# Transformer block: top-k attention, gated convolution and 32-expert mixture

A Trainium2 kernel in Tile, and a series of changes to it. Each change is traced through the code, then its result is given.

The kernel scores keys, finds per-row top-256 thresholds with `topk`, runs attention and a gated convolution, routes tokens, and then streams 32 experts through 96 weight chunks. In the expert loop, iteration i loads chunk i+6 into the 16 `"er"` slots of `big` (or, for a chunk in `SPARE`, into pages of `sp`), splits chunk i+2 into high and low pages with `w_split`, and runs the matmuls of chunk i as `gate_up` or `down`. Activation makes the high parts, DVE (with some help from Pool) the low parts, and PE accumulates three products per operand pair in PSUM. PE is held to code order by `tc.manual_schedule`; slots, data dependencies and semaphores are handled by the framework, with each tag's slots given out in the code order of first writes. Expert outputs are scattered into `y_d`, or kept on chip by `keep` for the last three experts, before `second_norm` writes the output.

## The inputs

The reference program's inputs, by name, type and shape:

~~~text
x: float32 [1, 1024, 1024]
w_in: float32 [1, 1024, 4936]
gate_bias: float32 [1, 2048]
w_attn_up: float32 [1, 512, 1024]
w_conv_up: float32 [1, 512, 1024]
conv_w: float32 [1, 3, 512]
w_out: float32 [1, 1024, 1024]
ln1_g: float32 [1, 1024]
ln1_b: float32 [1, 1024]
router_group_w: float32 [1, 1024, 4]
router_group_b: float32 [1, 4]
router_expert_w: float32 [1, 4, 1024, 8]
router_expert_b: float32 [1, 4, 8]
w_gate_e: float32 [1, 32, 1024, 512]
w_up_e: float32 [1, 32, 1024, 512]
w_down_e: float32 [1, 32, 512, 1024]
ln2_g: float32 [1, 1024]
ln2_b: float32 [1, 1024]
~~~

## The kernel

This version passes the check below. Parts that the changes do not touch are left out, as marked.

~~~python
import math
from contextlib import ExitStack, contextmanager
import numpy as np
import concourse.bass as bass
import concourse.tile as tile
from concourse import mybir
F32 = mybir.dt.float32
F32R = mybir.dt.float32r
I16 = mybir.dt.int16
U16 = mybir.dt.uint16
I32 = mybir.dt.int32
AF = mybir.ActivationFunctionType
OP = mybir.AluOpType
AX = mybir.AxisListType
P = 128
S = 1024
D = 1024
KT = D // P
NB = S // P
NH = 8
HD = 64
NE = 32
DE = 512
TOPK = 256
LN_EPS = 1e-5
ALPHA = 2.0 ** 0.25
NEG = -1.0e30
NOVF = 15
QUOTA = {"w": 5, "c": 8, "a": 3, "g": 3}
LATE = 20000
AHEAD = 2
BATCH = 6
SPARE = (5, 6, 11)
SPAGES = 8
PREFETCH = 6
FINE = 10
ORDER = (2, 3, 6, 7, 0, 1, 4, 5)
EARLY_OUT = 5
OUT_STEP = 2
SIG = 2
ATH = 1
ROWS_AT = (0, 4)
HOLD = 50
NSQ = 2
OHB = 8
SQT = "g"
E1 = 1
MEMS = 1
G0 = 2
LO0 = 2
ATAG = "c"
OUT_AT = 3
NT = 3
LAST = 4
DVE_NORM = ()
POOL_NORM = ()
FAST = ()
FINISH = {}
LAG = 3
EARLY_FIN = False
ACT_SUB = True
YTAG = {29: "aa", 30: "ac", 31: "cw"}
MINFILL = 400.
MINFILL0 = 500.
FILLEND = 32
ET = mybir.EngineType
def build(tc, I, out):
    nc = tc.nc
    es = ExitStack()
    PSUM = bass.MemoryType.PSUM
    const = es.enter_context(tc.tile_pool(name="const", bufs=1))
    dram = es.enter_context(tc.tile_pool(name="dram", bufs=1, space=bass.MemoryType.DRAM))
    ot_d = dram.tile([P, 4, S], F32, name="ot_d")
    qn_d = dram.tile([S, 512], F32, name="qn_d")
    ga_d = dram.tile([8, P, S], F32, name="ga_d")
    gc_d = dram.tile([8, P, S], F32, name="gc_d")
    h1_d = dram.tile([S, D], F32, name="h1_d")
    y_d = dram.tile([S, D], F32, name="y_d")
    def iota(shape, pattern, base, mult, name, pool=None):
        t = (pool or const).tile(shape, F32, name=name)
        nc.gpsimd.iota(t, pattern=pattern, base=base, channel_multiplier=mult,
                       allow_small_or_imprecise_dtypes=True)
        return t
    bias01 = const.tile([P, 2 * P], F32, name="bias01")
    diff = bias01[:, P:]
    nc.gpsimd.iota(diff, pattern=[[1, P]], base=0, channel_multiplier=-1, allow_small_or_imprecise_dtypes=True)
    identr = const.tile([P, P], F32R, name="identr")
# ... lines 88 to 91 left out
    wis = const.tile([P, NB, 8], F32, name="wis")
    big = es.enter_context(tc.tile_pool(name="big", bufs=16))
    pg = es.enter_context(tc.tile_pool(name="pg", bufs=1))
    def page(name, shape=(P, 1024), dt=F32, tag="w"):
        return pg.tile(list(shape), dt, name=name, tag=tag, bufs=QUOTA[tag])
    def prio(offset):
        @contextmanager
        def g():
            tc.cur_priority += offset
            yield
            tc.cur_priority -= offset
        return g()
    def slot(name, shape=(P, 1024), dt=F32R):
        return big.tile(list(shape), dt, name=name, tag="er")
    def part(name, shape, tag, bufs, dt=F32, pool=None):
        return (pool or kv).tile(list(shape), dt, name=name, tag=tag, bufs=bufs)
    exps = {}
    def split(src, hi, lo, hi_eng="act", lo_eng="dve"):
        if hi_eng == "act":
            exps["last"] = nc.scalar.activation(hi, src, AF.Copy).ins
        else:
            nc.vector.tensor_copy(hi, src)
        eng = nc.vector if lo_eng == "dve" else nc.gpsimd
        i = eng.tensor_tensor(lo, src, hi.bitcast(F32), op=OP.subtract)
        if lo_eng == "dve":
            exps["lo"] = i.ins
    def load_split(src, r, h, l, lo_eng="dve"):
        nc.sync.dma_start(r, src)
        split(r, h, l, lo_eng=lo_eng)
    def mm3(ps, sh, sl, mh, ml, start, stop):
        nc.tensor.matmul(ps, sh, mh, start=start, stop=False)
        nc.tensor.matmul(ps, sh, ml, start=False, stop=False)
        return nc.tensor.matmul(ps, sl, mh, start=False, stop=stop).ins
    dp = ExitStack()
    ps = dp.enter_context(tc.tile_pool(name="ps", bufs=2, space=PSUM))
    def psf(name, shape=(P, 512), tag="f", dt=F32):
        return ps.tile(list(shape), dt, name=name, tag=tag, bufs={"f": 2, "l": 3, "tr": 2, "pv": 1}[tag])
    d0 = ExitStack()
    kv = d0.enter_context(tc.tile_pool(name="kv", bufs=1))
    def load_pair(name, i, cols, tag, w, rtag="w"):
        r = page("wr", [P, 2, cols], tag=rtag)
        h = page("wh", [P, 2, cols], F32R, tag)
        l = page("wl", [P, 2, cols], F32R, tag)
        load_split(I[name][:, 2 * i:2 * i + 2], r, h, l)
        w[0].extend((h[:, 0], h[:, 1]))
        w[1].extend((l[:, 0], l[:, 1]))
# ... lines 138 to 148 left out
    cosb = const.tile([P, NB, 16], F32, name="cosb")
    nc.sync.dma_start(cosb, I["rope"][0])
    sinb = const.tile([P, NB, 16], F32, name="sinb")
    nc.sync.dma_start(sinb, I["rope"][1])
    gbias = const.tile([P, 16], F32, name="gbias")
    nc.sync.dma_start(gbias, I["gate_bias"])
    cw = const.tile([P, 4, 3], F32, name="cw")
    nc.sync.dma_start(cw, I["conv_w"])
    kT = kv.tile([P, 4, S], F32R, name="kT")
    kiT = [page("kiT", dt=F32R, tag="g") for _ in range(2)]
    vhl = kv.tile([P, NB, 2, P], F32R, name="vhl")
    def load_nat(name, cols, tags):
        w = [], []
        for i in range(4):
            load_pair(name, i, cols, tags[i], w, "wg"[i % 2])
        return w
    def proj_nat(w, cols, t):
        p = psf("pj")
        for k in range(KT):
            mm3(p[:, :cols], xh[k][:, t * P:(t + 1) * P], xl[k][:, t * P:(t + 1) * P], w[0][k], w[1][k],
                k == 0, k == KT - 1)
        return p
    def rope(n, t, heads):
        c = cosb[:, t, :][:, None, :].to_broadcast([P, heads, 16])
        s0 = sinb[:, t, 0:8][:, None, :].to_broadcast([P, heads, 8])
        s1 = sinb[:, t, 8:16][:, None, :].to_broadcast([P, heads, 8])
        a = kv.tile([P, 8, 16], F32, name="ropea", tag="ropea", bufs=1)
        b = kv.tile([P, 8, 16], F32, name="ropeb", tag="ropeb", bufs=1)
        a, b = a[:, :heads], b[:, :heads]
        nc.gpsimd.tensor_tensor(b[:, :, 0:8], n[:, :, 8:16], s0, op=OP.mult)
        nc.gpsimd.tensor_tensor(b[:, :, 8:16], n[:, :, 0:8], s1, op=OP.mult)
        nc.gpsimd.tensor_tensor(a, n[:, :, 0:16], c, op=OP.mult)
        nc.gpsimd.tensor_tensor(n[:, :, 0:16], a, b, op=OP.add)
    def stack(n, flip=0):
        st = page("st", [P, NH, 2, HD], F32R, "a")
        n3 = n.rearrange("p (h d) -> p h d", h=NH)
        for a, h0, h1 in ((0, 0, NH - flip), (1, NH - flip, NH)):
            if h1 > h0:
                nc.vector.tensor_copy(st[:, h0:h1, a], n3[:, h0:h1])
                nc.gpsimd.tensor_tensor(st[:, h0:h1, 1 - a], n3[:, h0:h1], st[:, h0:h1, a].bitcast(F32),
                                        op=OP.subtract)
        return st
    def stack_T(st, qT, half):
        tr = psf("tr", (P, 4, P), "tr", F32R)
        for h in range(4):
            nc.tensor.transpose(tr[:, h], st[:, 4 * half + h].rearrange("p a d -> p (a d)"), identr)
        nc.scalar.activation(qT[:, 4 * half:4 * half + 4], tr, AF.Copy)
# ... lines 196 to 222 left out
    for t in range(2, NB):
        p = proj_nat(w, 512, t)
        qn = part("qn", [P, 512], "u", 2)
        nc.scalar.activation(qn, p, AF.Copy)
        rope(qn.rearrange("p (h d) -> p h d", h=NH), t, NH)
        st = stack(qn)
        qT = page("qiT", [P, NH, P], F32R, "a")
        for half in range(2):
            stack_T(st, qT, half)
        L = (t + 1) * P
        sc = kv.tile([P, L], F32, name=f"score{t}")
        score[t] = sc
        for h in range(NH):
            for n0 in range(0, L, 512):
                n1 = min(L, n0 + 512)
                a = psf("sc", tag="l")[:, :n1 - n0]
                nc.tensor.matmul(a, qT[:, h], kiT[0][:, n0:n1], start=True, stop=False)
                nc.tensor.matmul(a, qT[:, h], kiT[1][:, n0:n1], start=False, stop=True)
                rl = part("rl", [P, 512], "ah", 2)[:, :n1 - n0]
                nc.scalar.activation(rl, a, AF.Relu)
                if h == 0:
                    nc.vector.tensor_scalar(sc[:, n0:n1], rl, wis[:, t, 0:1], 0.0, op0=OP.mult, op1=OP.add)
                else:
                    nc.vector.scalar_tensor_tensor(sc[:, n0:n1], rl, wis[:, t, h:h + 1], sc[:, n0:n1],
                                                   op0=OP.mult, op1=OP.add)
        nc.vector.tensor_tensor(sc[:, L - P:L], sc[:, L - P:L], bias01[:, P:], op=OP.add)
    w = load_nat("w_q", 512, "cccc")
    for t in range(NB):
        p = proj_nat(w, 512, t)
        qn = part("qn", [P, 512], "u", 2)
        nc.scalar.activation(qn, p, AF.Copy)
        rope(qn.rearrange("p (h d) -> p h d", h=NH), t, NH)
        nc.sync.dma_start(qn_d[t * P:(t + 1) * P, :], qn)
    junk = part("junk", [P, S], "pt", 4, U16)
    keys = kv.tile([P, 18 * P], U16, name="keys")
    def topk(blocks):
        ng = len(blocks)
        V = nc.vector
        def tmp(name, dt=F32):
            return const.tile([P, ng], dt, name=f"{name}{blocks[0]}")
        cnt, acc, neg, sg, off, need = [tmp(n) for n in ("cnt", "acc", "neg", "sg", "off", "need")]
        hi, lo, msk = [tmp(n, I32) for n in ("thi", "tlo", "msk")]
        L = [(t + 1) * P for t in blocks]
        key = [keys[:, sum(L[:i]):sum(L[:i + 1])] for i in range(ng)]
        def count(op, dt, c, o):
            for i in range(ng):
                V.tensor_scalar(junk[:, :L[i]], key[i].bitcast(dt), c[:, i:i + 1], None, op0=op, op1=OP.add,
                                accum_out=o[:, i:i + 1])
        def descend(name, base, dt, above=None):
            c = tmp(name)
            V.memset(c, base + 32768.0)
            for bit in range(15, -1, -1):
                count(OP.is_ge, dt, c, cnt)
                if above is not None:
                    V.tensor_tensor(cnt, cnt, above, op=OP.add)
                step = float(1 << bit)
                V.tensor_scalar(acc, cnt, TOPK - 0.5, step, op0=OP.is_ge, op1=OP.mult)
                V.scalar_tensor_tensor(c, acc, -step / 2 if bit else -1.0, c, op0=OP.add, op1=OP.add)
            return c
        for i, t in enumerate(blocks):
            h = score[t].bitcast(I16)[:, 1::2]
            m = junk[:, :L[i]].bitcast(I16)
            V.tensor_scalar(m, h, 0.0, 32767.0, op0=OP.is_lt, op1=OP.mult)
            V.tensor_tensor(key[i].bitcast(I16), h, m, op=OP.bitwise_xor)
        th = descend("th", -32768.0, I16)
        above = tmp("above")
        count(OP.is_gt, I16, th, above)
        V.tensor_scalar(neg, th, 0.0, None, op0=OP.is_lt)
        V.tensor_scalar(sg, neg, -2.0, 1.0, op0=OP.mult, op1=OP.add)
        V.tensor_scalar(off, neg, 65535.0, None, op0=OP.mult)
        for i, t in enumerate(blocks):
            low = score[t].bitcast(U16)[:, 0::2]
            V.tensor_scalar(junk[:, :L[i]], low, sg[:, i:i + 1], off[:, i:i + 1], op0=OP.mult, op1=OP.add)
            V.scalar_tensor_tensor(key[i], key[i].bitcast(I16), th[:, i:i + 1], junk[:, :L[i]], op0=OP.is_equal,
                                   op1=OP.mult)
        tl = descend("tl", 0.0, U16, above)
        V.tensor_copy(hi, th)
        V.tensor_scalar(msk, neg, 32767.0, None, op0=OP.mult)
        V.tensor_tensor(hi, hi, msk, op=OP.bitwise_xor)
        V.tensor_scalar(hi, hi, 16, None, op0=OP.logical_shift_left)
        V.tensor_tensor(tl, tl, sg, op=OP.mult)
        V.tensor_tensor(lo, tl, off, op=OP.add)
        V.tensor_tensor(hi, hi, lo, op=OP.bitwise_or)
        for i, t in enumerate(blocks):
            s = score[t]
            T = hi.bitcast(F32)[:, i:i + 1]
            jk, cm = junk[:, :L[i]], key[i]
            V.tensor_scalar(jk, s, T, None, op0=OP.is_gt, op1=OP.add, accum_out=cnt[:, i:i + 1])
            V.tensor_scalar(jk, s, T, None, op0=OP.is_equal)
            V.tensor_scalar(need[:, i:i + 1], cnt[:, i:i + 1], -1.0, float(TOPK), op0=OP.mult, op1=OP.add)
            V.tensor_tensor_scan(cm, jk, jk, 0.0, op0=OP.add, op1=OP.bypass)
            V.scalar_tensor_tensor(cm, cm, need[:, i:i + 1], jk, op0=OP.is_le, op1=OP.mult)
            V.scalar_tensor_tensor(s, s, T, cm, op0=OP.is_gt, op1=OP.add)
            nc.scalar.activation(s, s, AF.Copy, bias=NEG, scale=-NEG)
    def load_col(j, rtag="a"):
        r = page("cr", [P, KT, P], tag=rtag)
        h = page("ch", [P, KT, P], F32R)
        l = page("cl", [P, KT, P], F32R)
        load_split(I["w_ct"][j], r, h, l, "pool")
        return h, l
    def proj_col(j, use):
        h, l = load_col(j)
        for n in range(2):
            c = slice(n * 512, n * 512 + 512)
            p = psf("pc")
            for k in range(KT):
                mm3(p, h[:, k], l[:, k], xh[k][:, c], xl[k][:, c], k == 0, k == KT - 1)
            use(p, c)
    def load_up(name, j, late=False):
        w = page("uw", [P, 2, 4, P], F32R)
        r = page("ur", [P, 4, P], tag="a") if late else part("ur", [P, 4, P], "u", 2)
        load_split(I[name][j], r, w[:, 0], w[:, 1], "pool")
        return w
    convh, convl = [], []
    conv_y = {}
    def conv_in(i):
        cc = page("cc", tag="g")
        proj_col(3 * i, lambda p, c: nc.scalar.activation(cc[:, c], p, AF.Copy))
        proj_col(3 * i + 1, lambda p, c: nc.vector.tensor_tensor(cc[:, c], p, cc[:, c], op=OP.mult))
        y = page("y", tag="g")
        nc.vector.tensor_scalar(y, cc, cw[:, i, 2:3], None, op0=OP.mult)
        nc.vector.scalar_tensor_tensor(y[:, 1:], cc[:, :S - 1], cw[:, i, 1:2], y[:, 1:], op0=OP.mult, op1=OP.add)
        nc.vector.scalar_tensor_tensor(y[:, 2:], cc[:, :S - 2], cw[:, i, 0:1], y[:, 2:], op0=OP.mult, op1=OP.add)
        conv_y[i] = y
    def conv_out(i):
        y = conv_y[i]
        h = page("convh", dt=F32R, tag="c")
        l = page("convl", dt=F32R, tag="c")
        def gated(p, c):
            nc.vector.tensor_tensor(y[:, c], p, y[:, c], op=OP.mult)
            split(y[:, c], h[:, c], l[:, c], lo_eng="pool")
        proj_col(3 * i + 2, gated)
        convh.append(h)
        convl.append(l)
    def up_half(uw, xh, xl, n, p):
        for k in range(4):
            yield mm3(p, uw[:, 0, k], uw[:, 1, k], xh(k), xl(k), k == 0, k == 3)
    def gconv_tile(j):
        uw = load_up("w_cu", j)
        g = page("g", tag="g")
        proj_col(12 + j, lambda p, c: nc.scalar.activation(g[:, c], p, AF.Sigmoid, bias=gbias[:, 8 + j:9 + j],
                                                           scale=1.0))
        for n in range(2):
            c = slice(n * 512, n * 512 + 512)
            p = psf("pu")
            for _ in up_half(uw, lambda k: convh[k][:, c], lambda k: convl[k][:, c], n, p):
                pass
            nc.vector.tensor_tensor(g[:, c], p, g[:, c], op=OP.mult)
        nc.sync.dma_start(gc_d[j], g)
# ... lines 372 to 386 left out
    def load_att(i, c, h, l, tag):
        load_split(ot_d[:, 2 * i:2 * i + 2, c], page("ar", [P, 2, 512], tag=tag)[:, :, :c.stop - c.start], h, l)
# ... lines 389 to 418 left out
    def att_query(b):
        qn = part("aqn", [P, 512], "ah", 2)
        nc.sync.dma_start(qn, qn_d[b * P:(b + 1) * P, :])
        st = stack(qn, 4)
        qTs[b] = page("qT", [P, NH, P], F32R, "a")
        for half in range(2):
            yield 512
            stack_T(st, qTs[b], half)
    probs = {}
    def att_probs(b, hp):
        L = (b + 1) * P
# ... lines 430 to 454 left out
    def att_values(b, hp):
# ... lines 456 to 458 left out
        oT = oTs[b]
        pr = probs.pop((b, hp))
        o = psf("pv", (P, 256), "pv")
        halves = {}
        def products(k0, n):
            for i, w in enumerate(halves[k0]):
                if i:
                    yield 256 * n
                for kk in range(n):
                    k = k0 + kk
                    nc.tensor.matmul(o, vhl[:, k, g], w[:, kk].rearrange("p a q -> p (a q)"), start=k + i == 0,
                                     stop=k == b and i == 1)
        banks = [(k0, min(2, b + 1 - k0)) for k0 in range(0, b + 1, 2)]
        for i, (k0, n) in enumerate(banks):
            tr = psf("tr", (P, 2, 2, P), "tr")
            for kk in range(n):
                for a in range(2):
                    nc.tensor.transpose(tr[:, kk, a], pr[a][:, (k0 + kk) * P:(k0 + kk + 1) * P], ident)
            ph = part("ph", [P, 2, 2, P], "pt", 4, F32R)
            pl = part("pl", [P, 2, 2, P], "pt", 4, F32R)
            split(tr[:, :n], ph[:, :n], pl[:, :n])
            exps["ph"] = exps["last"]
            halves[k0] = ph, pl
            yield 256 * n
# ... lines 483 to 485 left out
        yield from products(*banks[-1])
        ob = part("ob", [HD, 256], "u", 2)
        nc.scalar.activation(ob, o[HD:P], AF.Copy)
        nc.vector.tensor_tensor(oT[0:HD, hp], o[0:HD, 0:P], ob[:, 0:P], op=OP.add)
        nc.vector.tensor_tensor(oT[HD:P, hp], o[0:HD, P:256], ob[:, P:256], op=OP.add)
        if hp == 3 and b < NB - 1:
            nc.sync.dma_start(ot_d[:, :, b * P:(b + 1) * P], oT)
        yield 256 * banks[-1][1]
    with prio(LATE):
        topk([2, 3, 4, 5])
        topk([6, 7])
    tensor_order = ExitStack()
    tensor_order.enter_context(tc.manual_schedule(engines={ET.PE}))
    units = [(b, hp) for b in range(NB) for hp in range(4)]
    fill = gattn()
    done = 0
    credit = 0.0
    weight = 0.0
    for i in range(FILLEND):
        const_w = MINFILL if i >= 8 else MINFILL0
        if i < len(units):
            L = (units[i][0] + 1) * P
# ... lines 508 to 514 left out
    for _ in att_query(0):
        pass
    for i in range(len(units) + AHEAD):
        gens = []
        if i == len(units) + ATH:
            ar = [page("ar", [P, 2, 512], tag=ATAG) for _ in range(2)]
            for k in range(2):
                nc.sync.dma_start(ar[k][:, :, :384], ot_d[:, 2 * k:2 * k + 2, 512:896])
        if i >= AHEAD:
            gens.append(att_values(*units[i - AHEAD]))
        if i % 4 == 0 and i // 4 + 1 < NB:
            gens.append(att_query(i // 4 + 1))
        if i < len(units):
            gens.append(att_probs(*units[i]))
        while gens:
            for gn in list(gens):
# ... lines 531 to 560 left out
    ovr = es.enter_context(tc.tile_pool(name="ovr", bufs=1, side="right"))
    sp = es.enter_context(tc.tile_pool(name="sp", bufs=SPAGES, side="right"))
    dr = ExitStack()
    rt = dr.enter_context(tc.tile_pool(name="rt", bufs=1, side="right"))
    wr = rt.tile([P, KT, 36], F32, name="wr")
    nc.sync.dma_start(wr, I["w_router"])
    rb = rt.tile([P, 36], F32, name="rb")
    nc.sync.dma_start(rb, I["b_router"].to_broadcast([P, 36]))
    lgt = rt.tile([P, NB, 36], F32, name="lgt")
    ones = rt.tile([P, P], F32, name="ones")
    nc.vector.memset(ones, 1.0)
    woh, wol = {}, {}
    def spage(name, dt=F32):
        return sp.tile([P, 1024], dt, name=name, tag="p")
    def load_out(i):
        if i in (2, 3, 6, 7):
            h, l = spage("woh", F32R), spage("wol", F32R)
        else:
            h = page("woh", dt=F32R, tag="w" if i in (4, 5) else "c")
            l = page("wol", dt=F32R, tag="w" if i in (4, 5) else "c")
        load_split(I["w_out"][:, i], page("wor", tag="c"), h, l)
        woh[i], wol[i] = h, l
    def norm_params(pool, i):
        g = pool("lng")
        nc.sync.dma_start(g, I["ln"][2 * i:2 * i + 1].to_broadcast([P, D]))
        b = pool("lnb")
        nc.sync.dma_start(b, I["ln"][2 * i + 1:2 * i + 2].to_broadcast([P, D]))
        return g, b
    def layer_norm(s, st, g, b, o, sq):
        nc.vector.tensor_scalar(st[:, 1:2], st[:, 0:1], -1.0 / D, None, op0=OP.mult)
        nc.scalar.activation(sq, s, AF.Square, bias=st[:, 1:2], scale=1.0, accum_out=st[:, 2:3])
        nc.vector.scalar_tensor_tensor(o, s, st[:, 1:2], g, op0=OP.add, op1=OP.mult)
        nc.vector.tensor_scalar(st[:, 3:4], st[:, 2:3], 1.0 / D, LN_EPS, op0=OP.mult, op1=OP.add)
        exps["sqrt"] = nc.scalar.activation(st[:, 4:5], st[:, 3:4], AF.Sqrt).ins
        nc.vector.reciprocal(st[:, 5:6], st[:, 4:5])
        for c in (slice(0, D // 2), slice(D // 2, D)):
            exps["h1"] = nc.vector.scalar_tensor_tensor(o[:, c], o[:, c], st[:, 5:6], b[:, c], op0=OP.mult,
                                                        op1=OP.add).ins
# ... lines 599 to 605 left out
    raw0 = [page("er", tag=t) for t in "wcc"] + [rt.tile([P, 1024], F32, name="er")]
# ... lines 607 to 612 left out
    upper = rt.tile([P, P], F32, name="upper")
    nc.gpsimd.iota(upper, pattern=[[1, P]], base=0, channel_multiplier=-1, allow_small_or_imprecise_dtypes=True)
    nc.vector.tensor_scalar(upper, upper, 0.0, None, op0=OP.is_gt)
    V = nc.vector
    gates = const.tile([P, 2, NB], F32, name="gates")
    M = [ovr.tile([P, NB, NE], F32, name=f"M{k}") for k in range(2)]
    R = [rt.tile([P, NB, 2, NE], F32, name=f"R{k}") for k in range(2)]
    msum = rt.tile([P, NB, NE], F32, name="msum")
    mpre = rt.tile([P, NB + 1, NE], F32, name="mpre")
    pos = ovr.tile([P, 2, NB], F32, name="pos")
    V.memset(mpre[:, 0], 0.0)
    early = rt.tile([P, 2 * NE], F32, name="early")
    def choose(b0, b1, inline):
        n = b1 - b0
        bs = slice(b0, b1)
        def small(name, shape):
            return rt.tile([P] + list(shape), F32, name=f"{name}{b0}")
        def first_max(vals, m, name):
            mxv = small(name + "m", [n])
            V.tensor_reduce(mxv, vals, axis=AX.X, op=OP.max)
            eq = small(name + "q", [n, m])
            V.tensor_tensor(eq, vals, mxv[:, :, None].to_broadcast([P, n, m]), op=OP.is_equal)
            V.scalar_tensor_tensor(eq, eq, -64.0, iota32[:, :m][:, None, :].to_broadcast([P, n, m]), op0=OP.mult,
                                   op1=OP.add)
            ix = small(name + "i", [n])
            V.tensor_reduce(ix, eq, axis=AX.X, op=OP.min)
            return mxv, ix
        def onehot(o, ix, m, base):
            V.scalar_tensor_tensor(o, ix[:, :, None].to_broadcast([P, n, m]), base,
                                   iota32[:, :m][:, None, :].to_broadcast([P, n, m]), op0=OP.add, op1=OP.is_equal)
            return o
# ... lines 644 to 655 left out
        def odds():
            ge = small("ge", [n, 4])
            V.tensor_tensor(ge, gl, gmax[:, :, None].to_broadcast([P, n, 4]), op=OP.subtract)
            V.tensor_tensor(v1, v1, v0, op=OP.subtract)
            nc.scalar.activation(ge, ge, AF.Exp)
            nc.scalar.activation(v1, v1, AF.Exp)
            return ge
# ... lines 663 to 671 left out
        def weights(ge):
            pgrp = small("pgrp", [n])
            V.tensor_reduce(pgrp, ge, axis=AX.X, op=OP.add)
            V.tensor_scalar(v0, v1, 1.0, None, op0=OP.add)
            V.tensor_tensor(v0, v0, pgrp, op=OP.mult)
            V.reciprocal(gates[:, 0, bs], v0)
            V.tensor_tensor(gates[:, 1, bs], gates[:, 0, bs], v1, op=OP.mult)
            for k in range(2):
                exps["R"] = nc.gpsimd.tensor_tensor(R[k][:, bs, 1], M[k][:, bs],
                                                    gates[:, k, bs][:, :, None].to_broadcast([P, n, NE]),
                                                    op=OP.mult).ins
        def places():
# ... lines 684 to 696 left out
            for t in range(b0, b1):
                for k in range(2):
                    ohs[t, k] = rt.tile([P, P], F32, name="oh", tag="oh", bufs=OHB)
                    V.tensor_scalar(ohs[t, k], iota128, pos[:, k, t:t + 1], None, op0=OP.is_equal)
            return ohs
        def collect(p, ohs):
            for i, (t, k) in enumerate(ohs):
                nc.tensor.matmul(p[:, 0:2 * NE], ohs[t, k], R[k][:, t].rearrange("p a e -> p (a e)"),
                                 start=i == 0, stop=i == len(ohs) - 1)
        return places, odds, weights, collect
    xns, h1s, mixed = {}, {}, {}
    def mix_step(t, n, k):
        cs, c = slice(t % 2 * P, t % 2 * P + P), slice(n * 512, n * 512 + 512)
        m = mt[t // 2][k // 2][:, k % 2]
        mm3(mixed[t, n], m[:, 0, cs], m[:, 1, cs], woh[k][:, c], wol[k][:, c],
            k == ORDER[0], k == ORDER[-1])
    def mix(t, between):
        xn = xns[t] = page("xn", tag="g")
        nc.sync.dma_start(xn, I["x"][t * P:(t + 1) * P, :])
# ... lines 716 to 754 left out
    def logits(t):
        hT = hTs.pop(t)
        p = psf("pj")
        for k in range(KT):
            nc.tensor.matmul(p[:, :36], hT[:, k], wr[:, k], start=k == 0, stop=k == KT - 1)
        V.tensor_tensor(lgt[:, t], p[:, :36], rb, op=OP.add)
    gidx = const.tile([P, NE], I32, name="gidx")
    gate = const.tile([P, NE], F32, name="gate")
# ... lines 763 to 783 left out
    def mpage(name, shape=(P, 1024), dt=F32, tag="m", bufs=5):
        return mg.tile(list(shape), dt, name=name, tag=tag, bufs=bufs)
    xg = {}
    def token_rows(i):
        xg[i] = page("xg", tag="a")
        nc.gpsimd.memset(xg[i], 0.0)
    raw, parts, xT, gu, act, hT = {}, {}, {}, {}, {}, {}
    def w_load(i, e, c, load):
        raw[e, c] = [spage("er") if i in SPARE else slot("er", dt=F32) for _ in range(4)]
        for j, r in enumerate(raw[e, c]):
            load(r, c, j)
    lo_tags = []
    def lo_page(j):
        if not lo_tags:
            lo_tags.extend("wwwgwwgg")
        return page("el", dt=F32R, tag=lo_tags.pop(0))
    def split_hi(e, c, j0, j1):
        if j0 == 0:
            parts[e, c] = [], []
        for j in range(j0, j1):
            parts[e, c][0].append(page("eh", dt=F32R, tag="c"))
            nc.scalar.activation(parts[e, c][0][j], raw[e, c][j], AF.Copy)
    def split_lo(e, c, engines):
        hi, lo = parts[e, c]
        r = raw[e, c]
        for eng in engines:
            j = len(lo)
            lo.append(lo_page(j))
            eng.tensor_tensor(lo[j], r[j], hi[j].bitcast(F32), op=OP.subtract)
        if len(lo) == 4:
            raw.pop((e, c))
    def w_split(e, c, pool=True):
        r = raw.pop((e, c))
        hi, lo = parts[e, c] = [], []
        for j in range(4):
            hi.append(page("eh", dt=F32R, tag="c"))
            lo.append(lo_page(j))
            split(r[j], hi[j], lo[j], lo_eng="pool" if pool and j == 3 else "dve")
        exps["ws"], exps["wv"] = exps["last"], exps["lo"]
    def gather(e, gi):
        nc.gpsimd.indirect_dma_start(out=xg[e % 3], out_offset=None, in_=h1_d,
                                     in_offset=bass.IndirectOffsetOnAxis(ap=gi, axis=0),
                                     bounds_check=S - 1, oob_is_err=False)
    def tokens_T(e):
        xT[e] = [mpage(n, [P, KT, P], F32R, "m", 5) for n in ("exh", "exl")]
        for half in range(2):
            tr = ps2.tile([P, 4, P], F32, name="etr", tag="etr")
            for k in range(4):
                kk = 4 * half + k
                nc.tensor.transpose(tr[:, k], xg[e % 3][:, kk * P:(kk + 1) * P], ident)
            split(tr, xT[e][0][:, 4 * half:4 * half + 4], xT[e][1][:, 4 * half:4 * half + 4])
    def gate_up(e, c, half):
        if half == 0:
            gu[e, c] = ps2.tile([P, DE], F32, name=f"gu{c}", tag=f"gu{c}")
        hi, lo = parts[e, c]
        for k in range(4 * half, 4 * half + 4):
            cs = slice((k % 2) * DE, (k % 2 + 1) * DE)
            mm3(gu[e, c], xT[e][0][:, k], xT[e][1][:, k], hi[k // 2][:, cs], lo[k // 2][:, cs], k == 0, k == KT - 1)
        if half == 0:
            return
        p = gu.pop((e, c))
        if c == 0:
            act[e] = mpage("sg", [P, DE], F32, "s", 2)
            nc.scalar.activation(act[e], p, AF.Sigmoid)
        V.tensor_tensor(act[e], p, act[e], op=OP.mult)
    def hidden_T(e):
        hT[e] = mpage("hT", [P, 2, 4, P], F32R, "m", 5)
        tr = ps2.tile([P, 4, P], F32, name="etr", tag="etr")
        for k in range(4):
            nc.tensor.transpose(tr[:, k], act[e][:, k * P:(k + 1) * P], ident)
        split(tr, hT[e][:, 0], hT[e][:, 1])
    def down(e, gt, between=None):
        py = [ps2.tile([P, 512], F32, name="py", tag="py", bufs=2) for _ in range(2)]
        hi, lo = parts[e, 2]
        for k in range(4):
            if between is not None:
                between(k)
            for n in range(2):
                cs = slice(n * 512, n * 512 + 512)
                mm3(py[n], hT[e][:, 0, k], hT[e][:, 1, k], hi[k][:, cs], lo[k][:, cs], k == 0, k == 3)
        if between is not None:
            between(4)
        yo = spage("yo")
        if e == NE - 1:
            keep(e, py, gt)
        for n in range(2):
            nc.scalar.activation(yo[:, n * 512:n * 512 + 512], py[n], AF.Copy, scale=gt)
        return yo
    def scatter(yo, si):
        nc.gpsimd.indirect_dma_start(out=y_d, out_offset=bass.IndirectOffsetOnAxis(ap=si, axis=0),
                                     in_=yo, in_offset=None, bounds_check=S - 1, oob_is_err=False, compute_op=OP.add)
    late = {}
    def keep(e, yo, gt=None):
        oh = spage("loh", F32R)
        yh, yl = (page("yh", [P, 2, 512], F32R, t) for t in YTAG[e])
        V.tensor_scalar(oh, iota_s, gidxf[:, e:e + 1], None, op0=OP.is_equal)
        for n in range(2):
            c = slice(n * 512, n * 512 + 512)
            if gt is None:
                with tc.issue_after(exps["ws"]), tc.issue_after(exps["wv"]):
                    split(yo[:, c], yh[:, n], yl[:, n])
            else:
                nc.scalar.activation(yh[:, n], yo[n], AF.Copy, scale=gt)
                V.scalar_tensor_tensor(yl[:, n], yo[n], gt, yh[:, n].bitcast(F32), op0=OP.mult, op1=OP.subtract)
        late[e] = oh, yh, yl
    sums = {}
    def products(t, which):
        for n in range(2):
            for i in which:
                if i == 0:
                    sums[t, n] = ps2.tile([P, DE], F32, name=f"gu{n}", tag=f"gu{n}")
                oh, yh, yl = late[NE - NT + i][:3]
                for w in (yh, yl):
                    nc.tensor.matmul(sums[t, n], oh[:, t * P:(t + 1) * P], w[:, n], start=i == 0 and w is yh,
                                     stop=i == NT - 1 and w is yl)
    def load_expert(e):
        def load(r, c, j):
            nc.sync.dma_start(r, I["w_e"][e][:, 1024 * (4 * c + j):1024 * (4 * c + j + 1)])
        return load
    chunks = [(0, 0)]
    for e in range(NE - 1):
        chunks += [(e, 1), (e + 1, 0), (e, 2)]
    chunks[-1:] = [(NE - 1, 1), (NE - 2, 2), (NE - 1, 2)]
    def next_load(i):
        if i < len(chunks):
            w_load(i, *chunks[i], load_expert(chunks[i][0]))
    raw[chunks[0]] = raw0
    for i in range(1, PREFETCH):
        next_load(i)
    with tc.manual_schedule(engines={ET.PE, ET.DVE, ET.Activation, ET.Pool}):
        G = nc.gpsimd
        with tc.issue_after(exps["sqrt"]):
            split_hi(*chunks[0], 0, 2)
        with tc.issue_after(exps["turn"]):
            split_hi(*chunks[0], 2, 4)
        for i in range(MEMS):
            token_rows(i)
        split_lo(*chunks[0], [G] * G0)
        with tc.issue_after(exps["R"]):
            split_lo(*chunks[0], [G] * (4 - G0))
            split_hi(*chunks[1], 0, 4)
        places, odds, weights, collect = choose(BATCH, NB, True)
        ohs = places()
        pi = psf("pi", tag="l")
        collect(pi, ohs)
        split_lo(*chunks[1], [G] * E1)
        V.tensor_tensor(gidx, pi[:, 0:NE], early[:, 0:NE], op=OP.add)
        V.tensor_tensor(gate, pi[:, NE:2 * NE], early[:, NE:2 * NE], op=OP.add)
        for e in range(3):
            if e >= MEMS:
                token_rows(e)
            gather(e, gidx[:, e:e + 1])
        pc = psf("pj")
        nc.tensor.matmul(pc[:, :NE], ones, mpre[:, NB], start=True, stop=True)
        cnts = ovr.tile([P, NE], F32, name="cnts")
        V.tensor_copy(cnts, pc[:, :NE])
        dr.close()
        mg = d2.enter_context(tc.tile_pool(name="mg", bufs=1, side="right"))
        ovp = d2.enter_context(tc.tile_pool(name="ovp", bufs=1, side="right"))
        dp.close()
        ps2 = d2.enter_context(tc.tile_pool(name="ps2", bufs=2, space=PSUM))
        split_lo(*chunks[1], [V] * (4 - E1))
        tokens_T(0)
    def rows_first(k):
        if k in ROWS_AT:
            for t in range(2):
                products(t, [ROWS_AT.index(k)])
    meanwhile = {NE - 2: lambda k: hidden_T(NE - 1) if k == 2 else None, NE - 1: rows_first}
    tensor_order = ExitStack()
    tensor_order.enter_context(tc.manual_schedule(engines={ET.PE}))
    if True:
        for i, (e, c) in enumerate(chunks):
            if i == HOLD:
                g2, b2 = norm_params(lambda n: slot(n, dt=F32), 1)
                sqs = [slot("sq", dt=F32) for _ in range(NSQ)]
                for sq in sqs:
                    V.memset(sq[:, 0:1], 0.0)
            next_load(i + PREFETCH)
            if i + 2 < len(chunks):
                w_split(*chunks[i + 2], i + 2 < len(chunks) - LAST)
            if c == 2:
                yo = down(e, gate[:, e:e + 1], meanwhile.get(e))
                if e < NE - NT:
                    scatter(yo, gidx[:, e:e + 1])
                else:
                    if e < NE - 1:
                        keep(e, yo)
                    late[e] += yo,
                continue
            gate_up(e, c, 0)
            if c == 0 and e > 0:
                hidden_T(e - 1)
            if c == 1:
                if e == NE - NT - 1:
                    iota_s = spage("iota_s")
                    nc.gpsimd.iota(iota_s, pattern=[[1, S]], base=0, channel_multiplier=0,
                                   allow_small_or_imprecise_dtypes=True)
                    gidxf = const.tile([P, NE], F32, name="gidxf")
                    V.tensor_copy(gidxf, gidx)
                if e + 1 < NE:
                    tokens_T(e + 1)
                if e + 3 < NE:
                    gather(e + 3, gidx[:, e + 3:e + 4])
            gate_up(e, c, 1)
    warm = const.tile([P, 1], F32, name="warm")
    eps = const.tile([P, 1], F32, name="eps")
    V.memset(eps, LN_EPS)
    def second_norm(rows):
        ys = [slot("yr", dt=F32) for t in range(NB)]
        sts = [mg.tile([P, 8], F32, name="lnst", tag="lnst", bufs=NB) for t in range(NB)]
        for t, y in enumerate(ys):
            nc.sync.dma_start(y, y_d[t * P:(t + 1) * P, :])
        def add(t, n):
            y, c = ys[t], slice(n * 512, n * 512 + 512)
            V.scalar_tensor_tensor(y[:, c], sums[t, n], 1.0, y[:, c], op0=OP.mult, op1=OP.add,
                                   accum_out=sts[t][:, 6 + n:7 + n])
        def square(t):
            y, st, sq = ys[t], sts[t], sqs[t % NSQ]
            if rows:
                V.tensor_scalar(st[:, 1:2], st[:, 6:7], st[:, 7:8], -1.0 / D, op0=OP.add, op1=OP.mult)
            else:
                nc.scalar.activation(sq, y, AF.Copy, accum_out=st[:, 0:1])
                V.tensor_scalar(st[:, 1:2], st[:, 0:1], -1.0 / D, None, op0=OP.mult)
            nc.scalar.activation(sq, y, AF.Square, bias=st[:, 1:2], scale=1.0, accum_out=st[:, 2:3])
        def root(t):
            st = sts[t]
            nc.scalar.activation(st[:, 4:5], st[:, 2:3], AF.Sqrt, bias=eps, scale=1.0 / D)
        def scale(t):
            y, st = ys[t], sts[t]
            if t in DVE_NORM:
                V.scalar_tensor_tensor(y, y, st[:, 1:2], g2, op0=OP.add, op1=OP.mult)
            elif ACT_SUB:
                nc.scalar.activation(y, y, AF.Identity, bias=st[:, 1:2], scale=1.0)
                nc.gpsimd.tensor_tensor(y, y, g2, op=OP.mult)
            else:
                nc.gpsimd.scalar_tensor_tensor(y, y, st[:, 1:2], g2, op0=OP.add, op1=OP.mult)
        def finish(t):
            y, st = ys[t], sts[t]
            if t in POOL_NORM:
                nc.scalar.activation(y, y, AF.Copy, scale=st[:, 5:6])
                nc.gpsimd.tensor_tensor(y, y, b2, op=OP.add)
            else:
                V.scalar_tensor_tensor(y, y, st[:, 5:6], b2, op0=OP.mult, op1=OP.add)
            nc.sync.dma_start(out[t * P:(t + 1) * P, :], y)
# ... lines 1028 to 1046 left out
    nbx = ovr.tile([P, NE], F32, name="nbx")
    nbi = ovr.tile([P, NE], I32, name="nbi")
# ... lines 1049 to 1051 left out
    oend = const.tile([P, NE], F32, name="oend")
    V.tensor_tensor_scan(oend, nbx, nbx, 0.0, op0=OP.add, op1=OP.bypass)
    obase = ovr.tile([P, NE], F32, name="obase")
    V.tensor_tensor(obase, oend, nbx, op=OP.subtract)
    ovs = const.tile([P, 2, NB], F32, name="ovs")
    ovm = ovr.tile([P, 2, NB], F32, name="ovm")
    for k in range(2):
        tmp = ovr.tile([P, NB, NE], F32, name="tmpo", tag="tmpo")
# ... lines 1060 to 1065 left out
    nov = const.tile([P, 1], I32, name="nov")
    V.tensor_copy(nov, oend[:, NE - 1:NE])
    it = const.tile([P, 1], F32, name="it")
    V.memset(it, 0.0)
    dg = const.tile([P, 2, NB, 2], F32, name="dg")
# ... lines 1071 to 1075 left out
    with tc.For_i(0, n_over, 1):
        ov = ovp.tile([P, 2 * NB], F32, name="ov", tag="ov")
        sc_ = ovp.tile([P, 4], F32, name="osc", tag="osc")
        V.tensor_scalar(sc_[:, 0:1], it, -128.0, None, op0=OP.mult)
        V.tensor_scalar(ov, ovs.rearrange("p k t -> p (k t)"), sc_[:, 0:1], None, op0=OP.add)
        po = ps2.tile([P, DE], F32, name="gu0", tag="gu0")
        for i in range(2 * NB):
            oh = ovp.tile([P, P], F32, name="oh2", tag="oh2", bufs=2)
# ... lines 1084 to 1086 left out
        oi = ovp.tile([P, 16], I32, name="oi", tag="oi")
        og = ovp.tile([P, 4], F32, name="og", tag="og")
        V.tensor_scalar(oi[:, 0:1], po[:, 0:1], 2.0 * S, None, op0=OP.add)
        V.tensor_copy(og[:, 0:1], po[:, 1:2])
        em = ovp.tile([P, NE], F32, name="em", tag="em")
# ... lines 1092 to 1095 left out
        def load(r, c, j):
            at = oi[:, 1 + 4 * c + j:2 + 4 * c + j]
            nc.gpsimd.indirect_dma_start(out=r, out_offset=None, in_=w_rows,
                                         in_offset=bass.IndirectOffsetOnAxis(ap=at, axis=0),
                                         bounds_check=NE * P * 12 - 1, oob_is_err=False)
# ... lines 1101 to 1124 left out
    def tiled(m):
        return c(m.reshape(-1, P, m.shape[1]).transpose(1, 0, 2))
# ... lines 1127 to 1160 left out
def kernel(**inputs):
    import concourse.bacc as _bacc
    from concourse.bass_utils import run_bass_kernel_spmd as _run
    arrays = pack(inputs)
    nc = _bacc.Bacc("TRN2", target_bir_lowering=False, num_devices=1)
    I = {n: nc.dram_tensor(f"in_{n}", a.shape, mybir.dt.from_np(a.dtype), kind="ExternalInput").ap()
         for n, a in arrays.items()}
    out = nc.dram_tensor("out_h", (S, D), F32, kind="ExternalOutput").ap()
    with tile.TileContext(nc, schedule_with_timeline_sim=True) as tc:
        build(tc, I, out)
    r = _run(nc, [{f"in_{n}": a for n, a in arrays.items()}], core_ids=[0])
    return r.results[0]["out_h"].reshape(1, S, D)
~~~

## The check

Each version is built for the chip and then run in the instruction-level simulator with its race detector on. The run must end, and the outputs must be finite and agree with the reference within bounds. A version can fail by a data race (a PSUM bank conflict among them), a semaphore race, a deadlock, NaN or inf, wrong values, a read of memory that it has not written, or a refusal by the build. The simulator fills memory that was never written with NaN and refuses most reads of bytes that still belong to an earlier tile. Tile gives a tile its slot at its first write; tiles of one tag take their slots in the order in which the code first writes them, while other ready work may be reordered; a deadlock over slots is found when the kernel is built.

## Change 1, to the kernel above

~~~diff
--- before.py
+++ after.py
@@ -812,14 +812,16 @@
             eng.tensor_tensor(lo[j], r[j], hi[j].bitcast(F32), op=OP.subtract)
         if len(lo) == 4:
             raw.pop((e, c))
-    def w_split(e, c, pool=True):
-        r = raw.pop((e, c))
-        hi, lo = parts[e, c] = [], []
-        for j in range(4):
+    def w_split(e, c, j0=0, j1=4):
+        if j0 == 0:
+            parts[e, c] = [], []
+        hi, lo = parts[e, c]
+        for j in range(j0, j1):
             hi.append(page("eh", dt=F32R, tag="c"))
             lo.append(lo_page(j))
-            split(r[j], hi[j], lo[j], lo_eng="pool" if pool and j == 3 else "dve")
-        exps["ws"], exps["wv"] = exps["last"], exps["lo"]
+            split(raw[e, c][j], hi[j], lo[j])
+        if j1 == 4:
+            raw.pop((e, c))
     def gather(e, gi):
         nc.gpsimd.indirect_dma_start(out=xg[e % 3], out_offset=None, in_=h1_d,
                                      in_offset=bass.IndirectOffsetOnAxis(ap=gi, axis=0),
@@ -832,7 +834,7 @@
                 kk = 4 * half + k
                 nc.tensor.transpose(tr[:, k], xg[e % 3][:, kk * P:(kk + 1) * P], ident)
             split(tr, xT[e][0][:, 4 * half:4 * half + 4], xT[e][1][:, 4 * half:4 * half + 4])
-    def gate_up(e, c, half):
+    def gate_up(e, c, half, later=None):
         if half == 0:
             gu[e, c] = ps2.tile([P, DE], F32, name=f"gu{c}", tag=f"gu{c}")
         hi, lo = parts[e, c]
@@ -842,17 +844,23 @@
         if half == 0:
             return
         p = gu.pop((e, c))
-        if c == 0:
-            act[e] = mpage("sg", [P, DE], F32, "s", 2)
-            nc.scalar.activation(act[e], p, AF.Sigmoid)
-        V.tensor_tensor(act[e], p, act[e], op=OP.mult)
+        def evict():
+            if c == 0:
+                act[e] = mpage("sg", [P, DE], F32, "s", 2)
+                nc.scalar.activation(act[e], p, AF.Silu)
+            else:
+                V.tensor_tensor(act[e], p, act[e], op=OP.mult)
+        if later is None:
+            evict()
+        else:
+            later.append(evict)
     def hidden_T(e):
         hT[e] = mpage("hT", [P, 2, 4, P], F32R, "m", 5)
         tr = ps2.tile([P, 4, P], F32, name="etr", tag="etr")
         for k in range(4):
             nc.tensor.transpose(tr[:, k], act[e][:, k * P:(k + 1) * P], ident)
         split(tr, hT[e][:, 0], hT[e][:, 1])
-    def down(e, gt, between=None):
+    def down(e, gt, between=None, later=None):
         py = [ps2.tile([P, 512], F32, name="py", tag="py", bufs=2) for _ in range(2)]
         hi, lo = parts[e, 2]
         for k in range(4):
@@ -880,8 +888,7 @@
         for n in range(2):
             c = slice(n * 512, n * 512 + 512)
             if gt is None:
-                with tc.issue_after(exps["ws"]), tc.issue_after(exps["wv"]):
-                    split(yo[:, c], yh[:, n], yl[:, n])
+                split(yo[:, c], yh[:, n], yl[:, n])
             else:
                 nc.scalar.activation(yh[:, n], yo[n], AF.Copy, scale=gt)
                 V.scalar_tensor_tensor(yl[:, n], yo[n], gt, yh[:, n].bitcast(F32), op0=OP.mult, op1=OP.subtract)
@@ -949,42 +956,49 @@
             for t in range(2):
                 products(t, [ROWS_AT.index(k)])
     meanwhile = {NE - 2: lambda k: hidden_T(NE - 1) if k == 2 else None, NE - 1: rows_first}
+    pending = []
     tensor_order = ExitStack()
     tensor_order.enter_context(tc.manual_schedule(engines={ET.PE}))
-    if True:
+    with tc.manual_schedule(engines={ET.DVE, ET.Activation, ET.Pool}):
         for i, (e, c) in enumerate(chunks):
             if i == HOLD:
                 g2, b2 = norm_params(lambda n: slot(n, dt=F32), 1)
                 sqs = [slot("sq", dt=F32) for _ in range(NSQ)]
-                for sq in sqs:
-                    V.memset(sq[:, 0:1], 0.0)
             next_load(i + PREFETCH)
-            if i + 2 < len(chunks):
-                w_split(*chunks[i + 2], i + 2 < len(chunks) - LAST)
+            ahead = chunks[i + 2] if i + 2 < len(chunks) else None
+            if c == 1 and e + 1 < NE:
+                tokens_T(e + 1)
+            due, pending = pending, []
+            for f in due:
+                f()
+            if c == 1 and e + 3 < NE:
+                gather(e + 3, gidx[:, e + 3:e + 4])
+            if ahead:
+                w_split(*ahead, 0, 1)
             if c == 2:
-                yo = down(e, gate[:, e:e + 1], meanwhile.get(e))
+                yo = down(e, gate[:, e:e + 1], meanwhile.get(e), pending if e < NE - 1 else None)
                 if e < NE - NT:
-                    scatter(yo, gidx[:, e:e + 1])
+                    pending.append(lambda e=e, yo=yo: scatter(yo, gidx[:, e:e + 1]))
+                elif e < NE - 1:
+                    pending.append(lambda e=e, yo=yo: keep(e, yo))
+                    pending.append(lambda e=e, yo=yo: late.__setitem__(e, late[e] + (yo,)))
                 else:
-                    if e < NE - 1:
-                        keep(e, yo)
                     late[e] += yo,
+            else:
+                gate_up(e, c, 0)
+                if c == 0 and e > 0:
+                    hidden_T(e - 1)
+            if ahead:
+                w_split(*ahead, 1, 4)
+            if c == 2:
                 continue
-            gate_up(e, c, 0)
-            if c == 0 and e > 0:
-                hidden_T(e - 1)
-            if c == 1:
-                if e == NE - NT - 1:
-                    iota_s = spage("iota_s")
-                    nc.gpsimd.iota(iota_s, pattern=[[1, S]], base=0, channel_multiplier=0,
-                                   allow_small_or_imprecise_dtypes=True)
-                    gidxf = const.tile([P, NE], F32, name="gidxf")
-                    V.tensor_copy(gidxf, gidx)
-                if e + 1 < NE:
-                    tokens_T(e + 1)
-                if e + 3 < NE:
-                    gather(e + 3, gidx[:, e + 3:e + 4])
-            gate_up(e, c, 1)
+            if c == 1 and e == NE - NT - 1:
+                iota_s = spage("iota_s")
+                nc.gpsimd.iota(iota_s, pattern=[[1, S]], base=0, channel_multiplier=0,
+                               allow_small_or_imprecise_dtypes=True)
+                gidxf = const.tile([P, NE], F32, name="gidxf")
+                V.tensor_copy(gidxf, gidx)
+            gate_up(e, c, 1, pending)
     warm = const.tile([P, 1], F32, name="warm")
     eps = const.tile([P, 1], F32, name="eps")
     V.memset(eps, LN_EPS)
~~~

The expert loop now traces its DVE, Activation and Pool work in manual order, splits `w_split` in two, defers `gate_up` evictions, scatters and `keep` through `pending`, uses `Silu`, and drops the `sqs` memsets. Two things are to be checked: whether every page that `w_split` awaits is freed by work not queued behind it, and whether each deferred closure runs before its result is read.

`w_split` writes chunk i+2 in iteration i. The eight `"c"` slots then hold the `eh` pages of chunks i and i+1, and `"wwwgwwgg"` asks for five `"w"` and three `"g"` pages per two chunks, which is `QUOTA`. Page j therefore waits for page j of chunk i, released by PE matmuls on chunk i. Those read pages split before iteration i, `xT[e]` or `hT[e]` from an earlier iteration, and PSUM slots evicted earlier. Between the two halves of `gate_up`, `hidden_T(e - 1)` reads an `act` that `due` has finished. PE keeps its own order, so nothing they need is queued behind the split. At index 3 the first `yo` is written between the two halves of the split; chunks 5 and 6 fill the eight `"p"` slots, and page 0 of chunk 5, split just before, returns one. `sqs` is first written by `square`, after the loop.

Closures in `pending` run at the top of the next iteration. The multiply for (e, 1), index 3e+1, is traced at 3e+2 before `hidden_T(e)`, and the `Silu` for (e, 0) before that. `act[31]` is finished at 94, before `hidden_T(NE - 1)` inside `down`. `keep` for experts 29 and 30 runs at 91 and 95, before `products` reads `late`. Expert 31 leaves nothing pending.

Verdict: it passes the check.

Result: the version passed the check.

## Change 2, on top of change 1

~~~diff
--- before.py
+++ after.py
@@ -872,10 +872,15 @@
         if between is not None:
             between(4)
         yo = spage("yo")
-        if e == NE - 1:
-            keep(e, py, gt)
-        for n in range(2):
-            nc.scalar.activation(yo[:, n * 512:n * 512 + 512], py[n], AF.Copy, scale=gt)
+        def evict():
+            if e == NE - 1:
+                keep(e, py, gt)
+            for n in range(2):
+                nc.scalar.activation(yo[:, n * 512:n * 512 + 512], py[n], AF.Copy, scale=gt)
+        if later is None:
+            evict()
+        else:
+            later.append(evict)
         return yo
     def scatter(yo, si):
         nc.gpsimd.indirect_dma_start(out=y_d, out_offset=bass.IndirectOffsetOnAxis(ap=si, axis=0),
~~~

The change wraps the copies from `py` into `yo` in a closure that `down` appends to `pending`, so they are traced in the next loop iteration, except for the last expert. Two things are to be checked: whether both `py` banks are evicted before the next `down` writes that tag, and whether each `yo` is filled before the `scatter` or `keep` that reads it.

`down` fills two `py` tiles of a tag with `bufs=2`, so the next `down` needs both back. For experts 0 to 29, `down(e)` stands at index 3e+3, its copies are traced from `due` at 3e+4, and the next `down` follows two or more iterations later. `down` for expert 30 is at 94 and for 31 at 95, but `for f in due:` runs before `down` in iteration 95. Expert 31 receives `None` and evicts at once. The work traced between, `w_split(*ahead, 1, 4)` and `tokens_T`, waits on PE matmuls and transposes that need no `py` slot back.

`later.append(evict)` executes inside `down`, before the loop appends the `scatter` or `keep` lambda to the same list, and `due` is walked in order. `evict` closes over that call's own `py`, `gt` and `yo`; the lambdas bind `e=e, yo=yo`. The first `yo` is written at index 4: chunks 5 and 6 held eight `"p"` slots, and the split of chunk 5 in iteration 3 returned four. Each reader of `yo` thus follows its writer.

Verdict: it passes the check.

Result: the version passed the check.

## Change 3, on top of change 2

~~~diff
--- before.py
+++ after.py
@@ -255,7 +255,7 @@
         nc.sync.dma_start(qn_d[t * P:(t + 1) * P, :], qn)
     junk = part("junk", [P, S], "pt", 4, U16)
     keys = kv.tile([P, 18 * P], U16, name="keys")
-    def topk(blocks):
+    def topk(blocks, scalar=False):
         ng = len(blocks)
         V = nc.vector
         def tmp(name, dt=F32):
@@ -263,12 +263,43 @@
         cnt, acc, neg, sg, off, need = [tmp(n) for n in ("cnt", "acc", "neg", "sg", "off", "need")]
         hi, lo, msk = [tmp(n, I32) for n in ("thi", "tlo", "msk")]
         L = [(t + 1) * P for t in blocks]
-        key = [keys[:, sum(L[:i]):sum(L[:i + 1])] for i in range(ng)]
+        if scalar:
+            key = [part("key", [P, S], "pt", 4, U16)[:, :n] for n in L]
+            signs = part("signs", [P, S], "pt", 4, I16)
+            scratch = signs.bitcast(U16)
+        else:
+            key = [keys[:, sum(L[:i]):sum(L[:i + 1])] for i in range(ng)]
+            scratch = junk
+        def sign_sums(dt, b, o):
+            for i in range(ng):
+                nc.scalar.activation(signs[:, :L[i]], key[i].bitcast(dt), AF.Sign, bias=b[:, i:i + 1], scale=1.0,
+                                     accum_out=o[:, i:i + 1])
+        def descend_signs(name, base, dt, above=None):
+            c, b, total, sign, least = [tmp(name + n) for n in ("", "b", "s", "g", "l")]
+            V.memset(b, 0.5 - (base + 32768.0))
+            for i in range(ng):
+                if above is None:
+                    V.memset(least[:, i:i + 1], L[i] - 511.0)
+                else:
+                    V.tensor_scalar(least[:, i:i + 1], above[:, i:i + 1], 2.0 * L[i] - 511.0, None, op0=OP.add)
+            for bit in range(15, -1, -1):
+                sign_sums(dt, b, total)
+                for i in range(ng):
+                    nc.scalar.activation(sign[:, i:i + 1], total[:, i:i + 1], AF.Sign, bias=least[:, i:i + 1],
+                                         scale=1.0)
+                if bit:
+                    for i in range(ng):
+                        nc.scalar.activation(b[:, i:i + 1], sign[:, i:i + 1], AF.Identity, bias=b[:, i:i + 1],
+                                             scale=-float(1 << bit) / 2)
+            V.scalar_tensor_tensor(c, sign, 0.5, b, op0=OP.mult, op1=OP.subtract)
+            return c
         def count(op, dt, c, o):
             for i in range(ng):
                 V.tensor_scalar(junk[:, :L[i]], key[i].bitcast(dt), c[:, i:i + 1], None, op0=op, op1=OP.add,
                                 accum_out=o[:, i:i + 1])
         def descend(name, base, dt, above=None):
+            if scalar:
+                return descend_signs(name, base, dt, above)
             c = tmp(name)
             V.memset(c, base + 32768.0)
             for bit in range(15, -1, -1):
@@ -281,19 +312,23 @@
             return c
         for i, t in enumerate(blocks):
             h = score[t].bitcast(I16)[:, 1::2]
-            m = junk[:, :L[i]].bitcast(I16)
+            m = scratch[:, :L[i]].bitcast(I16)
             V.tensor_scalar(m, h, 0.0, 32767.0, op0=OP.is_lt, op1=OP.mult)
             V.tensor_tensor(key[i].bitcast(I16), h, m, op=OP.bitwise_xor)
         th = descend("th", -32768.0, I16)
         above = tmp("above")
-        count(OP.is_gt, I16, th, above)
+        if scalar:
+            V.tensor_scalar(acc, th, -1.0, -0.5, op0=OP.mult, op1=OP.add)
+            sign_sums(I16, acc, above)
+        else:
+            count(OP.is_gt, I16, th, above)
         V.tensor_scalar(neg, th, 0.0, None, op0=OP.is_lt)
         V.tensor_scalar(sg, neg, -2.0, 1.0, op0=OP.mult, op1=OP.add)
         V.tensor_scalar(off, neg, 65535.0, None, op0=OP.mult)
         for i, t in enumerate(blocks):
             low = score[t].bitcast(U16)[:, 0::2]
-            V.tensor_scalar(junk[:, :L[i]], low, sg[:, i:i + 1], off[:, i:i + 1], op0=OP.mult, op1=OP.add)
-            V.scalar_tensor_tensor(key[i], key[i].bitcast(I16), th[:, i:i + 1], junk[:, :L[i]], op0=OP.is_equal,
+            V.tensor_scalar(scratch[:, :L[i]], low, sg[:, i:i + 1], off[:, i:i + 1], op0=OP.mult, op1=OP.add)
+            V.scalar_tensor_tensor(key[i], key[i].bitcast(I16), th[:, i:i + 1], scratch[:, :L[i]], op0=OP.is_equal,
                                    op1=OP.mult)
         tl = descend("tl", 0.0, U16, above)
         V.tensor_copy(hi, th)
@@ -306,7 +341,7 @@
         for i, t in enumerate(blocks):
             s = score[t]
             T = hi.bitcast(F32)[:, i:i + 1]
-            jk, cm = junk[:, :L[i]], key[i]
+            jk, cm = scratch[:, :L[i]], key[i]
             V.tensor_scalar(jk, s, T, None, op0=OP.is_gt, op1=OP.add, accum_out=cnt[:, i:i + 1])
             V.tensor_scalar(jk, s, T, None, op0=OP.is_equal)
             V.tensor_scalar(need[:, i:i + 1], cnt[:, i:i + 1], -1.0, float(TOPK), op0=OP.mult, op1=OP.add)
@@ -324,7 +359,7 @@
         h, l = load_col(j)
         for n in range(2):
             c = slice(n * 512, n * 512 + 512)
-            p = psf("pc")
+            p = psf("pc", tag="l")
             for k in range(KT):
                 mm3(p, h[:, k], l[:, k], xh[k][:, c], xl[k][:, c], k == 0, k == KT - 1)
             use(p, c)
@@ -492,8 +527,8 @@
             nc.sync.dma_start(ot_d[:, :, b * P:(b + 1) * P], oT)
         yield 256 * banks[-1][1]
     with prio(LATE):
+        topk([6, 7], True)
         topk([2, 3, 4, 5])
-        topk([6, 7])
     tensor_order = ExitStack()
     tensor_order.enter_context(tc.manual_schedule(engines={ET.PE}))
     units = [(b, hp) for b in range(NB) for hp in range(4)]
~~~

The change runs `topk([6, 7])` first with sign sums on the scalar engine, places its keys and `signs` under tag `"pt"`, and moves `proj_col`'s PSUM tile to tag `"l"`. Two things are to be checked: whether `descend_signs` reaches the same thresholds as `descend`, and whether `signs`, both `key` tiles, `junk`, `ph` and `pl` can share four `"pt"` slots without a deadlock.

`b` holds 0.5 − c for the candidate c of `descend`: `V.memset(b, 0.5 - (base + 32768.0))`. The Trainium skill's page on ScalarE activation tables gives an fp32 fma of input, scale and bias, and an accumulator over the fp32 results. An integer key plus `b` is never zero, so with G of L keys at or above c, `total` is 2G − L. Adding `L[i] - 511.0` gives 2G − 511, positive exactly when G ≥ 256. For the low words `above` is 2A − L, and the sum becomes 2(G + A) − 511. `b` moves by half of `1 << bit` against c, and the last line yields c or c − 1. All values are exact in fp32, so the thresholds agree.

Each `"pt"` tile is 2 KiB per partition. Code order of first writes is `signs`, two `key` tiles, then `junk`: four slots. `ph` and `pl` wait for a release. Both `topk` calls read scores and constants from earlier code and run on DVE and Activation, while only `ET.PE` is in manual order. They finish without any attention matmul, and their slots return.

Verdict: it passes the check.

Result: the version passed the check.

## Change 4, on top of change 2

~~~diff
--- before.py
+++ after.py
@@ -844,16 +844,10 @@
         if half == 0:
             return
         p = gu.pop((e, c))
-        def evict():
-            if c == 0:
-                act[e] = mpage("sg", [P, DE], F32, "s", 2)
-                nc.scalar.activation(act[e], p, AF.Silu)
-            else:
-                V.tensor_tensor(act[e], p, act[e], op=OP.mult)
-        if later is None:
-            evict()
-        else:
-            later.append(evict)
+        if c == 0:
+            act[e] = mpage("sg", [P, DE], F32, "s", 2)
+            nc.scalar.activation(act[e], p, AF.Sigmoid)
+        V.tensor_tensor(act[e], p, act[e], op=OP.mult)
     def hidden_T(e):
         hT[e] = mpage("hT", [P, 2, 4, P], F32R, "m", 5)
         tr = ps2.tile([P, 4, P], F32, name="etr", tag="etr")
~~~

The change has `gate_up` evict its PSUM tile at once, with `Sigmoid` and a vector multiply in place of the deferred `Silu` closure, leaving `later` unused. Two things are to be checked: whether `act[e]` holds the full gated product when `hidden_T` transposes it, and whether the immediate eviction, in manual engine order, waits only on matmuls whose operands come from earlier work.

For `c == 0` the code writes `Sigmoid` of `p` into `act[e]` and then multiplies by `p`; for `c == 1` the same `V.tensor_tensor` multiplies by the second projection. Each is traced in its own iteration: (e, 1) at index 3e+1, while `hidden_T(e)` is called at 3e+2. For expert 31 the evictions are at 92 and 93, and `hidden_T(NE - 1)` runs inside `down` at 94. The product is complete at every transpose. Tag `"s"` has two slots, and `act[e - 2]` was read one expert earlier.

The eviction is the last DVE and Activation work of iteration i. Its matmuls read pages of chunk i, split in iteration i−2 or before the loop, and `xT[e]` from `tokens_T(e)`, traced at (e−1, 1) or before the loop. PE's `hidden_T(e - 1)` between the halves needs `act[e - 1]`, evicted one iteration earlier. `gu0` and `gu1` have two slots each, so the tile replaced is that of expert e - 2, evicted two experts ago. `w_split(*ahead, 1, 4)`, ahead of the eviction, waits for pages that those PE matmuls release without it. No wait points at work queued behind it.

Verdict: it passes the check.

Result: the version passed the check.

## Change 5, on top of change 2

~~~diff
--- before.py
+++ after.py
@@ -969,6 +969,9 @@
             if i == HOLD:
                 g2, b2 = norm_params(lambda n: slot(n, dt=F32), 1)
                 sqs = [slot("sq", dt=F32) for _ in range(NSQ)]
+            if i == HOLD + 2:
+                for sq in sqs:
+                    V.memset(sq[:, 0:1], 0.0)
             next_load(i + PREFETCH)
             ahead = chunks[i + 2] if i + 2 < len(chunks) else None
             if c == 1 and e + 1 < NE:
~~~

The change adds memsets of the first column of each `sqs` tile two iterations after `HOLD`, before that iteration's `next_load` and `w_split` calls. Two things are to be checked: whether `g2`, `b2` and the raw tiles written before `sqs` take no more `"er"` slots than earlier `w_split` calls free, and whether the memsets wait on nothing that follows them in DVE order.

Iteration 50 begins with chunks 52 to 55 in all 16 `"er"` slots. The `w_split` calls of iterations 50 and 51 release chunks 52 and 53, which is 8 slots. First writes before the memsets are `lng` and `lnb`, then chunk 56 from `next_load` at 50 and chunk 57 at 51: 2 + 4 + 4 = 10. After eight of them, chunks 54, 55 and 56, two tiles of chunk 57, `lng` and `lnb` fill the pool: 4 + 4 + 4 + 2 + 2 = 16. The third tile of chunk 57 waits, and the two `sqs` come eleventh and twelfth.

The memsets open iteration 52 on DVE, which is in manual order. The next slots come from chunk 54, whose subtracts are in that iteration's `w_split`, behind the memsets. So memset waits for slot, slot for subtract, subtract for memset.

Activation runs on a little: it copies chunk 54 into `"c"` pages, then stops at chunk 55. Chunk 53's pages stay held because `gate_up(18, 0)` needs `xT[18]`, whose low half is also DVE work behind the memsets.

Verdict: it deadlocks.

Result: the version deadlocked.

~~~text
DeadlockException: Deadlock detected!
Tile er_10980 (needed by I-10984, InstDMACopy from kernel.py::913) is waiting for a slot of tag 'er' (without tag= or offset=, a tile's tag is its name) of pool 'big' (bufs=16); all of that tag's slots are held by er_10788, er_10789, er_10790, er_10791, er_10841, er_10842, er_10843, er_10844, er_10920, er_10921, er_10922, er_10923, er_10978, er_10979, lnb_10916, lng_10914.
Tile eh_11115 (needed by I-11117, InstActivation from kernel.py::111) is waiting for a slot of tag 'c' of pool 'pg' (bufs=8); all of that tag's slots are held by eh_10988, eh_11019, eh_11023, eh_11027, eh_11065, eh_11082, eh_11086, eh_11090.
If the tiles on a line above must be live at the same time, raise bufs= for their tag or give some of them another tag.
[cut]
~~~

## Change 6, to the kernel above

~~~diff
--- before.py
+++ after.py
@@ -880,8 +880,7 @@
         for n in range(2):
             c = slice(n * 512, n * 512 + 512)
             if gt is None:
-                with tc.issue_after(exps["ws"]), tc.issue_after(exps["wv"]):
-                    split(yo[:, c], yh[:, n], yl[:, n])
+                split(yo[:, c], yh[:, n], yl[:, n])
             else:
                 nc.scalar.activation(yh[:, n], yo[n], AF.Copy, scale=gt)
                 V.scalar_tensor_tensor(yl[:, n], yo[n], gt, yh[:, n].bitcast(F32), op0=OP.mult, op1=OP.subtract)
~~~

The change removes the two `tc.issue_after` blocks around the `split` in `keep`, so those copies and subtractions are no longer queued behind the latest `w_split` instructions. Two things are to be checked: whether `yh` and `yl` can take their `YTAG` pages without blocking the `eh` and `el` pages of later chunks, and whether data dependencies alone order the `split` after the writes to `yo`.

`YTAG` gives expert 29 two `"a"` pages and expert 30 one `"a"` and one `"c"`; expert 31 takes the branch that the diff leaves alone. The three `"a"` pages serve `xg`, whose tiles are read for experts 29, 30 and 31 by `tokens_T` in iterations 85, 88 and 91. `keep` stands at 90 for expert 29, which needs two, and at 94 for expert 30, which needs the third. `el` uses only `"w"` and `"g"`. The last `eh` page of the expert loop is written by `w_split` in iteration 93, so the `"c"` page of expert 30 comes after every `eh` of that loop in code order, and `down` on chunk 94 releases four.

`down` writes both 512-column halves of `yo` with `AF.Copy`; `split` reads each half, and its subtract reads `yh`. These read-after-write edges are tracked per tile and get semaphores. `tc.issue_after` added only a scheduling edge without a wait. The `split` still follows the matmuls of its own `down`, and no `w_split` of the expert loop waits on PE work that reads `yh` or `yl`: `products` first reads them in iteration 95, and the last split of that loop, of chunk 95, waits for the matmuls of chunk 93. An earlier place in the queue closes no circle.

Verdict: it passes the check.

Result: the version passed the check.
